# A change to a kernel

A Trainium2 kernel in Tile. Each change is traced through the code before it is run; then its result is given, and at the end why.

## The inputs

From the reference program:

~~~python
D_MODEL = 1024
BATCH = 1
SEQ = 512
DEPTH = 2
CHUNK = 64
N_META = 16
PAD_FRONT = 128 - N_META
Q_BLOCK = 128
NORM_EPS = 1e-6
NEG_INF = -1e30
A_HEADS = 8
A_DIM = 64
IDX_HEADS = 8
IDX_DIM = 64
IDX_SCALE = (IDX_DIM ** -0.5) * (IDX_HEADS ** -0.5)
TOPK_MAX = 256
B_HEADS = 4
B_DK = 64
B_DV = 128
GLA_GATE_RANK = 16
GLA_TAU = 16.0
C_HEADS = 4
C_DK = 64
C_DV = 128
ROPE_BASE = 10000.0
D_HEADS = 8
D_DIM = 64
REL_BUCKETS = 32
REL_MAX_DIST = 128
SPLIT_AB = (A_HEADS * A_DIM, A_HEADS * A_DIM, A_HEADS * A_DIM, A_HEADS * A_DIM,
            IDX_HEADS * IDX_DIM, IDX_DIM, IDX_HEADS,
            B_HEADS * B_DK, B_HEADS * B_DK, B_HEADS * B_DV, B_HEADS * B_DV, GLA_GATE_RANK)
SPLIT_CD = (C_HEADS * C_DK, C_HEADS * C_DK, C_HEADS * C_DV, C_HEADS * C_DV,
            D_HEADS * D_DIM, D_HEADS * D_DIM, D_HEADS * D_DIM, D_HEADS * D_DIM)
W_AB = sum(SPLIT_AB)
W_CD = sum(SPLIT_CD)
MIX_AB = A_HEADS * A_DIM + B_HEADS * B_DV
_drawn_inputs = setup_inputs
def setup_inputs(seed: int = 0) -> dict:
    key = jax.random.key(seed)
    ks = jax.random.split(key, 11)
    n_even = (DEPTH + 1) // 2
    n_odd = DEPTH // 2
    f32 = jnp.float32
    nrm = lambda k, shape, fan: jax.random.normal(k, shape, f32) * fan ** -0.5
    return {
        'x': jax.random.normal(ks[0], (BATCH, SEQ, D_MODEL), f32),
        'meta_tokens': jax.random.normal(ks[1], (N_META, D_MODEL), f32),
        'rel_bias': 0.1 * jax.random.normal(ks[2], (REL_BUCKETS, A_HEADS), f32),
        'norm_g': 1.0 + 0.02 * jax.random.normal(ks[3], (DEPTH, D_MODEL), f32),
        'final_g': 1.0 + 0.02 * jax.random.normal(ks[4], (D_MODEL,), f32),
        'w_in_ab': nrm(ks[5], (n_even, D_MODEL, W_AB), D_MODEL),
        'gla_gate_w2': nrm(ks[6], (n_even, GLA_GATE_RANK, B_HEADS * B_DK), GLA_GATE_RANK),
        'gla_gate_b': 0.1 * jax.random.normal(ks[7], (n_even, B_HEADS * B_DK), f32),
        'w_out_ab': nrm(ks[8], (n_even, MIX_AB, D_MODEL), MIX_AB),
        'w_in_cd': nrm(ks[9], (n_odd, D_MODEL, W_CD), D_MODEL),
        'w_out_cd': nrm(ks[10], (n_odd, MIX_CD, D_MODEL), MIX_CD),
    }
def setup_inputs(seed=0):
    import zlib
    import numpy as np
    out = dict(_drawn_inputs(seed))
    spreads = {}
    factors = {'rel_bias': 8.0, 'final_g': 2.876, 'gla_gate_b': 2.713}
    for name, (base, spread) in spreads.items():
        noise = np.random.default_rng([zlib.crc32(name.encode()), seed]).standard_normal(out[name].shape)
        drawn = base * np.exp(spread * noise) if base else spread * noise
        out[name] = __import__('jax').numpy.asarray(drawn.astype(out[name].dtype))
    for name, factor in factors.items():
        out[name] = (out[name] * factor).astype(out[name].dtype)
    return out
~~~

## The kernel

This version passes the check below. Parts that the changes do not touch are left out, as marked.

~~~python
import math
from contextlib import ExitStack
import concourse.bass as bass
import concourse.tile as tile
from concourse import mybir
from concourse.masks import make_identity
from concourse._compat import with_exitstack
F32 = mybir.dt.float32
F32R = mybir.dt.float32r
I32 = mybir.dt.int32
AF = mybir.ActivationFunctionType
ALU = mybir.AluOpType
AX = mybir.AxisListType
P = 128
DM = 1024
KT = DM // P
NMETA = 16
SEQ = 512
T = NMETA + SEQ
NB = SEQ // P
T0 = NMETA + 2 * P
EPS = 1e-6
NEG = -1e30
MARK = -3e38
TOPK = 128
IDX_SCALE = (64 ** -0.5) * (8 ** -0.5)
AQ, AK, AV, AG, IQ, IK, IW, BQ, BK, BV, BG, BA = (
    0, 512, 1024, 1536, 2048, 2560, 2624, 2632, 2888, 3144, 3656, 4168)
CQ, CK, CV, CG, DQ, DK, DV, DG = 0, 256, 512, 1024, 1536, 2048, 2560, 3072
WCOL = P
SROW = 656
G128 = [math.exp(128.0 * math.log(1.0 - 2.0 ** (-5 - h))) for h in range(4)]
def blk(b):
    return slice(NMETA + P * b, NMETA + P * (b + 1))
class Kernel:
    def __init__(self, ctx, tc, ins, out):
# ... lines 37 to 39 left out
        pool = lambda name, **k: ctx.enter_context(tc.tile_pool(name=name, bufs=1, **k))
# ... lines 41 to 54 left out
    def name(self, s):
        self.n += 1
        return f"{s}_{self.n}"
    def acc(self):
        t = self.pp.tile([P, 1024], F32, tag="acc", bufs=2, name=self.name("acc"))
        return t[:, 512 - T0:512 - T0 + T]
    def s(self):
        return self.pp.tile([P, 512], F32, tag=self.PS["s"][0], bufs=self.PS["s"][1], name=self.name("s"))
    def tr(self):
        return self.pp.tile([P, 512], F32, tag=self.PS["tr"][0], bufs=self.PS["tr"][1], name=self.name("tr"))
    def pv(self):
        return self.pp.tile([P, 512], F32, tag=self.PS["pv"][0], bufs=self.PS["pv"][1], name=self.name("pv"))
    def st(self, dt=F32):
        return self.wk.tile([P, T], dt, tag="st", bufs=self.ST, name=self.name("st"))
    def wt(self, dt=F32):
        return self.wk.tile([P, T], dt, tag="wt", bufs=self.WT, name=self.name("wt"))
    def pt(self, dt=F32):
        return self.wk.tile([P, 512], dt, tag="pt", bufs=self.PT, name=self.name("pt"))
    def vt(self, dt=F32):
        return self.wk.tile([P, 768], dt, tag="vt", bufs=8, name=self.name("vt"))
    def lt(self, dt=F32):
        return self.wk.tile([P, T], dt, tag="lt", bufs=8, name=self.name("lt"))
    def gv(self):
        return self.wk.tile([P, 512], F32, tag="gv", bufs=2, name=self.name("gv"))
    def gt(self):
        return self.wk.tile([P, T], F32, tag="gt", bufs=self.GT, name=self.name("gt"))
    def tiny(self, shape):
        return self.sm.tile(shape, F32, tag="tiny", bufs=12, name=self.name("tiny"))
    def mid(self, shape):
        return self.sm.tile(shape, F32, tag="mid", bufs=4, name=self.name("mid"))
    ST, WT, PT, GT = 10, 10, 8, 2
    RAW, WB = 5, 5
    WEVERY, WAHEAD, WPOOL = 1, 2, 4
    NL = (2, 5)
    LASTK = 4
    XL, XC, XN, XW, PW, PL = 2, 9, (0, 1, 1, 2), (1, 3, 6, 9, 12), 2, 1
    WARM = 46
    LAG = {"a": 5, "d": 6, "t": 3, "v": 5, "n": 9, "s": 6, "k": 13}
    TOPY = 3
    PS = {"s": ("x", 3), "tr": ("x", 3), "pv": ("y", 1)}
    UNITS = ((((0, 0), (1, 144)), (((0, 0, 144), (1, 0, 272)),)),
             (((2, 0),), (((2, 0, 400),),)),
             (((3, 0),), (((3, 0, 272),), ((3, 272, 528),))))
    def hi(self, out, src, scale=None):
        self.nc.scalar.activation(out, src, AF.Copy, scale=1.0 if scale is None else scale)
    def lo(self, out, src, hi, scale=None, eng=None):
        nc = self.nc
        h = hi.bitcast(F32)
        if scale is None:
            (eng or nc.vector).tensor_tensor(out, src, h, op=ALU.subtract)
        else:
            nc.vector.scalar_tensor_tensor(out, src, scale, h, op0=ALU.mult, op1=ALU.subtract)
    COMB = "ikw"
    HALVES = (slice(0, T0), slice(T0, T))
    def plan(self):
        tiles = []
        def add(src, *cols, halves=(0, 1)):
            tiles.extend((src, c, h) for c in cols for h in halves)
        add("w_in_ab", IQ, self.COMB, *(IQ + P * p for p in range(1, 4)))
        for word in self.L1.split():
            p = int(word[1:] or 0)
            if word[0] == "V":
                add("w_in_ab", *(AV + P * f for f in range(4)))
            elif word[0] == "G":
                add("w_in_ab", BQ + P * p, BK + P * p, *(c + P * h for h in (2 * p, 2 * p + 1) for c in (BV, BG)))
            elif word[0] == "A":
                add("w_in_ab", *(c + P * p for c in (AQ, AK, AG)))
        add("w_out_ab", *(P * f for f in range(KT)), halves=(1, 0))
        for word in self.L2.split():
            p = int(word[1:] or 0)
            if word[0] == "V":
                add("w_in_cd", *(DV + P * f for f in range(4)))
            elif word[0] == "R":
                add("w_in_cd", CQ + P * p, CK + P * p, *(c + P * h for h in (2 * p, 2 * p + 1) for c in (CV, CG)))
            elif word[0] == "S":
                add("w_in_cd", *(c + P * p for c in (DQ, DK, DG)))
        for n in range(2):
            add("w_out_cd", n, halves=[4, 5, 6, 7, 0, 1, 2, 3])
        return tiles
    def load(self):
        nc = self.nc
        if not self.tiles:
            return
        src, col, i = key = self.tiles.pop(0)
        raw = self.wp.tile([P, 512], F32, tag="raw", bufs=self.RAW, name=self.name("raw"))
# ... lines 140 to 142 left out
        else:
# ... lines 144 to 149 left out
            for at, lo, n in cols:
                nc.sync.dma_start(r[:, :, at:at + n], w[:, lo:lo + n].rearrange("(k p) c -> p k c", p=P))
        self.raws.append((key, raw))
    def split_next(self):
        nc = self.nc
        if not self.raws:
            return
        key, raw = self.raws.pop(0)
        wh = self.wp.tile([P, 512], F32R, tag="wh", bufs=self.WB, name=self.name("wh"))
        wl = self.wp.tile([P, 512], F32R, tag="wl", bufs=self.WB, name=self.name("wl"))
        if self.nw < self.PW:
            nc.gpsimd.tensor_scalar(wh, raw, 1.0, 1.0, op0=ALU.mult, op1=ALU.mult)
        else:
            self.hi(wh, raw)
        self.nw += 1
        pool = self.nw <= self.PL or self.nw * self.WPOOL % 8 < self.WPOOL
        self.lo(wl, raw, wh, eng=nc.gpsimd if pool else nc.vector)
        self.ready.append((key, wh, wl))
        self.load()
    def weights(self, *key):
        if not self.ready:
            self.split_next()
        k, wh, wl = self.ready.pop(0)
        assert k == key, (k, key)
        if key[0] == "w_out_cd":
            return wh, wl
        return [x.rearrange("p (k c) -> p k c", k=KT // 2) for x in (wh, wl)]
    def begin(self, src, col, xh, xl, frames=False, order=range(KT)):
# ... lines 178 to 181 left out
        if frames:
            a = self.pp.tile([P, 1024], F32, tag="acc", bufs=2, name=self.name("acc"))[:, :SEQ]
# ... lines 184 to 187 left out
        def products(ks, cols=None, tick=True):
            for k in ks:
                if ws[k // 4] is None:
                    ws[k // 4] = self.weights(src, col, k // 4)
                wh, wl = ws[k // 4]
                for i, (w, x) in enumerate(((wh, xh), (wh, xl), (wl, xh))):
                    for c in parts if cols is None else [cols]:
                        nc.tensor.matmul(a[:, c.start - c0:c.stop - c0], w[:, k % 4, :], x[:, k, c],
                                         start=k == order[0] and i == 0, stop=k == order[-1] and i == 2)
                if tick:
                    self.tick(1 if cols is None else (cols.stop - cols.start) / T)
        return a, products
    def project(self, *args, **kw):
        a, products = self.begin(*args, **kw)
        products(list(kw.get("order", range(KT))))
        return a
    def add(self, steps, wait=1, name=None):
        self.chains.append([self.now + wait, steps, name])
    def tick(self, n=1):
        self.owed += n
        while self.owed >= 1:
            self.owed -= 1
            self.now += 1
            if self.now % self.WEVERY == 0 and len(self.ready) < self.WAHEAD:
                self.split_next()
            due = [c for c in self.chains if c[0] <= self.now]
# ... lines 214 to 220 left out
    def wait(self, t):
        while self.now < t:
            yield t - self.now
    def finish(self, name=None):
        for _ in range(10000):
            if not any(name is None or c[2] == name for c in self.chains):
                return
            self.tick()
        raise AssertionError(name)
    def transpose(self, out, in_):
        n, p0 = in_.shape[0], in_.start_partition
        p0 = p0() if callable(p0) else p0
        self.nc.tensor.transpose(out, in_, self.ident[p0:p0 + n, p0:p0 + n])
    def consts(self):
        nc, ins = self.nc, self.ins
        nc.scalar.preload_act_table_set("natural_log_exp_and_others")
        self.ident = self.cp.tile([P, P], F32, name="ident")
# ... lines 238 to 241 left out
        self.one = self.cp.tile([P, 1], F32, name="one")
        nc.vector.memset(self.one, 1.0)
        self.eps = self.cp.tile([P, 1], F32, name="eps")
        nc.vector.memset(self.eps, EPS)
        self.gains = self.cp.tile([P, 18], F32, name="gains")
        self.g = self.gains[:, :16].rearrange("p (l k) -> p l k", l=2)
        self.gb = self.gains[:, 16:18]
    def late_consts(self):
        nc, ins = self.nc, self.ins
        def load(name, shape, src, dt=F32):
            t = self.cp.tile(shape, dt, name=name)
            nc.sync.dma_start(t, src, allow_slow_non_contiguous=True)
            return t
        self.ones = self.cp.tile([P, P], F32, name="ones")
        nc.gpsimd.memset(self.ones, 1.0)
        self.w2 = self.cp.tile([P, 256], F32, name="w2")
# ... lines 258 to 263 left out
        self.attm = [self.cp.tile([NMETA, NMETA], F32, name=f"attm{i}") for i in range(2)]
        for t in self.attm:
            nc.gpsimd.memset(t, 0.0)
        self.ptm = self.cp.tile([96, 512], F32R, name="ptm")
    def rstd(self, out, ms, n):
        nc = self.nc
        nc.scalar.activation(out, ms, AF.Ln, bias=self.eps[:out.shape[0], 0:1], scale=1.0 / n)
        nc.scalar.activation(out, out, AF.Exp, scale=-0.5)
    def load_x(self):
        nc, ins = self.nc, self.ins
        self.hh = self.big.tile([P, KT, T], F32R, tag="hh", name=self.name("hh"))
        self.hl = self.big.tile([P, KT, T], F32R, tag="hl", name=self.name("hl"))
# ... lines 276 to 293 left out
        def square(b):
            n = NMETA if b is None else P
            ss = self.tiny([P, 2])
            junk = self.wt()
            x0, x1 = xs[b]
            nc.scalar.activation(junk[:n, :512], x0[:n], AF.Square, accum_out=ss[:n, 0:1])
            junk = self.wt()
            nc.vector.scalar_tensor_tensor(junk[:n, :512], x1[:n], 1.0, x1[:n], op0=ALU.mult, op1=ALU.mult,
                                           accum_out=ss[:n, 1:2])
            nc.vector.tensor_tensor(ms[b][:n], ss[:n, 0:1], ss[:n, 1:2], op=ALU.add)
        def norm(b):
            n = NMETA if b is None else P
            x0, x1 = xs[b]
            r = ms[b][:n]
            self.rstd(r, r, DM)
            nc.vector.tensor_scalar(x0[:n], x0[:n], r, None, op0=ALU.mult)
            nc.gpsimd.tensor_scalar(x1[:n], x1[:n], r, 1.0, op0=ALU.mult, op1=ALU.mult)
        def turn(group, t0, k):
            tr = self.s()
            j, c = k // 4, slice(P * (k % 4), P * (k % 4 + 1))
            at = 0
            for b in group:
                n = NMETA if b is None else P
                self.transpose(tr[:, at:at + n], xs[b][j][:n, c])
                at += n
            g = self.g[:, 0, k:k + 1]
            c = slice(t0, t0 + at)
            self.hi(self.hh[:, k, c], tr[:, :at], scale=g)
            self.lo(self.hl[:, k, c], tr[:, :at], self.hh[:, k, c], scale=g)
# ... lines 323 to 349 left out
    def q_stack(self, a, scale):
        e, o = self.st(F32R), self.st(F32R)
        w = a.shape[1]
        off = T - w
        e, o = e[:, off:], o[:, off:]
        self.hi(e[0:64], a[0:64], scale)
        self.hi(o[64:128], a[64:128], scale)
        self.lo(e[64:128], a[0:64], e[0:64], scale)
        self.lo(o[0:64], a[64:128], o[64:128], scale)
        return e, o, off
    def k_stack(self, a):
        e, o, l = self.st(F32R), self.st(F32R), self.st(F32R)
        self.hi(e[0:64], a[0:64])
        self.hi(o[64:128], a[64:128])
        self.hi(e[64:128], a[0:64])
        self.hi(o[0:64], a[64:128])
        self.lo(l[0:64], a[0:64], e[0:64])
        self.lo(l[64:128], a[64:128], o[64:128])
        return e, o, l
    def qk(self, out, q, k, l, odd, qs, ks):
        nc = self.nc
        r = slice(64, 128) if odd else slice(0, 64)
        nc.tensor.matmul(out, q[:, qs], k[:, ks], start=True, stop=False)
        nc.tensor.matmul(out, q[r, qs], l[r, ks], start=False, stop=True)
    def qk_banks(self, banks, q, k, kl, odd, frames=False):
        at = 0
        for prods in banks:
            s = self.s()
            n = 0
            for b, k0, k1 in prods:
                qs = slice(P * b, P * (b + 1)) if frames else blk(b)
                self.qk(s[:, n:n + k1 - k0], q, k, kl, odd, qs, slice(k0, k1))
                n += k1 - k0
            yield s[:, :n], at, prods
            at += n
    def indexer(self, first, a):
        nc = self.nc
        w = "w_in_ab"
        e, o, _ = self.q_stack(first, 1.0)
        self.ba = self.lt()
        nc.vector.tensor_copy(self.ba[64:128], a[64:128])
        ik, ikl = self.st(F32R), self.st(F32R)
        self.hi(ik[0:64], a[0:64])
        self.hi(ik[64:128], a[0:64])
        self.lo(ikl[0:64], a[0:64], ik[0:64])
        self.lo(ikl[64:128], a[0:64], ik[0:64])
        self.iw = self.big.tile([P, NB, 8], F32, tag="iw", name="iw")
        self.score = [self.lt() for _ in range(NB)]
        self.add(self.index_weights(), self.LAG["v"])
        self.add(self.index_steps(0, (e, o), ik, ikl), self.LAG["s"])
        for p in range(1, 4):
            e, o, _ = self.q_stack(self.project(w, IQ + P * p, self.hh, self.hl, frames=True), 1.0)
            self.add(self.index_steps(p, (e, o), ik, ikl), self.LAG["s"], f"i{p}")
    def index_weights(self):
        tr = self.tr()
        for b in range(NB):
            self.transpose(tr[:, 64 * b:64 * b + 64], self.ba[64:128, blk(b)])
        self.nc.vector.tensor_copy(self.iw, tr[:, :256].rearrange("p (b c) -> p b c", b=NB)[:, :, 0:8])
        yield 1
# ... lines 409 to 429 left out
    def topk(self):
# ... lines 431 to 434 left out
        for r in range(TOPK // 8):
            for b in range(NB):
                nk = NMETA + P * (b + 1)
                sc = self.score[b][:, :nk]
                m8 = self.sm.tile([P, 8], F32, tag="m8", bufs=4, name=self.name("m8"))
# ... lines 440 to 448 left out
    def bias_steps(self):
        nc, ins = self.nc, self.ins
        rb = self.cp.tile([32, 8], F32, name="rb")
        nc.sync.dma_start(rb, ins["rel_bias"])
        oh = self.wt()
        oh2 = self.wt()
        nc.sync.dma_start(oh[:32, :512], ins["c_bucket"][:, :512])
        nc.sync.dma_start(oh2[:32, :SROW - 512], ins["c_bucket"][:, 512:])
        self.reps = []
        yield 8
        s1, s2 = self.s(), self.s()
        nc.tensor.matmul(s1[:8, :512], rb, oh[:32, :512], start=True, stop=True)
        nc.tensor.matmul(s2[:8, :SROW - 512], rb, oh2[:32, :SROW - 512], start=True, stop=True)
        r = self.wt()
        r2 = self.wt()
        nc.vector.tensor_copy(r[:8, :512], s1[:8, :512])
        nc.vector.tensor_copy(r2[:8, :SROW - 512], s2[:8, :SROW - 512])
        self.rows = self.dp.tile([8, SROW], F32, name="rows")
        nc.sync.dma_start(self.rows[:, :512], r[:8, :512])
        nc.sync.dma_start(self.rows[:, 512:], r2[:8, :SROW - 512])
        for h in range(8):
            t = self.dp.tile([P, SROW], F32, name=f"rep{h}")
            row = self.rows[h:h + 1, :]
            nc.sync.dma_start(t, bass.AP(tensor=row.tensor, offset=row.offset, ap=[[0, P], [1, SROW]]))
            self.reps.append(t)
        yield 1
    def strip(self, h):
        t = self.lt()
        row = self.reps[h][0:1, :]
        src = bass.AP(tensor=row.tensor, offset=row.offset + P - 1, ap=[[SROW - 1, P], [1, T]])
        self.nc.sync.dma_start(t, src)
        return t
    def values(self, src, col):
        nc = self.nc
        vh = [self.vt(F32R) for _ in range(NB)]
        vl = [self.vt(F32R) for _ in range(NB)]
        vm = self.wk.tile([96, 512], F32R, tag="vm", bufs=1, name=self.name("vm"))
        for t in vh + vl:
            nc.gpsimd.memset(t.rearrange("p (f c) -> p f c", f=4)[:, :, 64:128].bitcast(F32), 0.0)
        early = []
        if self.second:
            for f in range(2):
                a, products = self.begin(src, col + P * f, self.hh, self.hl)
                products(range(4), self.HALVES[0])
                if f == 0:
                    self.second()
                products(range(4, KT), self.HALVES[0])
                early.append((a, products))
            self.second = None
        for f in range(4):
            if f < len(early):
                a, products = early[f]
                products(range(KT), self.HALVES[1])
            else:
                a = self.project(src, col + P * f, self.hh, self.hl)
            v = self.wt()
            nc.scalar.copy(v, a)
            self.add(self.value_steps(f, v, vh, vl, vm), self.LAG["v"], f"v{f}")
        return vh, vl, vm
    def value_steps(self, f, v, vh, vl, vm):
# ... lines 509 to 514 left out
        for b in range(NB):
            self.transpose(t[:, P * b:P * (b + 1)], v[:, blk(b)])
        heads = lambda x: x[:, 192 * f:192 * f + 192].rearrange("p (o c) -> p o c", c=64)[:, 0:3:2, :]
        for b in range(NB):
            tb = t[:, P * b:P * (b + 1)].rearrange("p (o c) -> p o c", o=2)
# ... lines 520 to 529 left out
    def vcols(self, t, p, odd):
        return t[:, 192 * p + 64 * odd:192 * p + 64 * odd + P]
    def weights_meta(self, pm, g):
        t = self.tr()
        n = 2 * P
        for i in range(2):
            self.transpose(t[:32, P * i:P * (i + 1)], pm[:, 2 * g + i].rearrange("p o c -> p (o c)"))
        c = slice(n * g, n * (g + 1))
        self.hi(self.ptm[0:32, c], t[:32, :n])
        self.hi(self.ptm[64:96, c], t[:32, :n])
        self.lo(self.ptm[32:64, c], t[:32, :n], self.ptm[0:32, c])
    TILES = ((((0, 0, 2), (1, 1, 1)),), (((0, 2, 2), (1, 2, 2)), ((2, 2, 2), (3, 3, 1))))
    def weights_turned(self, w, bank):
# ... lines 543 to 553 left out
        for j, b0, nb in bank:
            parts.append((j, b0, nb, ph[:, at:at + P * nb], pl[:, at:at + P * nb]))
            at += P * nb
        return parts
    def weighted(self, o, parts, v, p, odd, first, last):
        nc = self.nc
        vh, vl, vm = v
        if first is not None:
            c = slice(2 * P * first, 2 * P * (first + 1))
            nc.tensor.matmul(o[:, c], vm[:, P * p:P * (p + 1)], self.ptm[:, c], start=True, stop=False)
        for i, (j, b0, nb, ph, pl) in enumerate(parts):
            dst = o[:, P * b0:P * (b0 + nb)]
            xh, xl = self.vcols(vh[j], p, odd), self.vcols(vl[j], p, odd)
            nc.tensor.matmul(dst, xh, ph, start=False, stop=False)
            nc.tensor.matmul(dst, xh, pl, start=False, stop=False)
            nc.tensor.matmul(dst, xl, ph, start=False, stop=last and i == len(parts) - 1)
    def pair(self, scores, pm, v, p, gates, tmp, lag, meta=None):
        ws, turned, at = {}, {}, {}
        o = None
        for word in self.PAIR.split():
            odd, u = int(word[1]), int(word[2])
            if word[0] == "S":
                yield from scores(odd, u, ws)
                at[odd, min(u, 1)] = self.now + lag
            elif word[0] == "M":
                yield from self.wait(max(at[0, u], at[1, u]))
                self.weights_meta(pm, u)
                yield 1
            elif word[0] == "T":
                yield from self.wait(at[odd, u])
                turned[odd, u] = []
                for bank in self.TILES[u]:
                    turned[odd, u] += self.weights_turned({b: ws[odd, b] for b in (2 * u, 2 * u + 1)}, bank)
                    at[odd, u] = self.now + self.LAG["t"]
                    yield 1
                for b in (2 * u, 2 * u + 1):
                    del ws[odd, b]
            elif word[0] == "P":
                yield from self.wait(at[odd, u])
                if o is None:
                    o = self.pv()
                self.weighted(o, turned.pop((odd, u)), v, p, odd, u if odd == 0 else None, odd == 1)
                yield 1
            elif word[0] == "L" and meta:
                yield from meta(odd)
        while not gates:
            yield 1
        self.nc.vector.tensor_tensor(tmp[:, NMETA:], o, gates[0][:, NMETA:], op=ALU.mult)
        if meta:
            yield from meta(2)
    PAIR = "S00 S10 S01 S11 S02 M00 T00 T10 S12 P00 P10 L00 M01 T01 L10 T11 P01 P11"
    def new_mix(self):
        self.mx = self.big.tile([P, KT, T], F32, tag="mx", name=self.name("mx"))
    def split_mix(self, ks, frames=False):
        c = slice(NMETA, T) if frames else slice(0, T)
        for f in ks:
            self.hi(self.mh[:, f, c], self.mx[:, f, c])
            self.lo(self.ml[:, f, c], self.mx[:, f, c], self.mh[:, f, c])
    def new_parts(self):
        return [self.big.tile([P, KT, T], F32R, tag=t, name=self.name(t)) for t in ("hh", "hl")]
    def gate(self, src, col, frames=False):
        nc = self.nc
        a = self.project(src, col, self.hh, self.hl, frames=frames)
        c = slice(T - a.shape[1], T)
        t, e = self.gt(), self.wt()
        nc.scalar.activation(e[:, c], a, AF.Exp, scale=-1.0)
        nc.scalar.copy(t[:, c], a)
        nc.scalar.activation(e[:, c], e[:, c], AF.Ln, bias=self.one[:, 0:1])
        nc.scalar.activation(e[:, c], e[:, c], AF.Exp, scale=-1.0)
        nc.gpsimd.tensor_tensor(t[:, c], t[:, c], e[:, c], op=ALU.mult)
        return t
    def values_a(self):
        self.va = self.values("w_in_ab", AV)
    def attention_a(self, p):
        w = "w_in_ab"
        strips = [self.strip(2 * p + odd) for odd in range(2)]
        qe, qo, _ = self.q_stack(self.project(w, AQ + P * p, self.hh, self.hl), 0.125)
        ke, ko, kl = self.k_stack(self.project(w, AK + P * p, self.hh, self.hl))
        gates = []
        if p > 1:
            self.finish(f"a{p - 2}")
        self.add(self.attention_steps(p, (qe, qo), (ke, ko), kl, strips, gates), self.LAG["s"], f"a{p}")
        gates.append(self.gate(w, AG + P * p))
    def attention_steps(self, p, qs, ks, kl, strips, gates):
        nc = self.nc
        v = self.va
        tmp = self.mx[:, p]
        lm = self.tiny([NMETA, 2, NMETA])
        pm = self.pmt()
        def scores(odd, u, ws):
            blocks, banks = self.UNITS[u]
            q, k, strip = qs[odd], ks[odd], strips[odd]
# ... lines 646 to 683 left out
        def meta(step):
            if step == 0:
                m2 = self.tiny([NMETA, 2])
                nc.vector.tensor_reduce(m2, lm, axis=AX.X, op=ALU.max)
                nc.vector.tensor_tensor(lm, lm, m2.unsqueeze(2).broadcast_to([NMETA, 2, NMETA]), op=ALU.subtract)
                nc.scalar.activation(lm, lm, AF.Exp)
                nc.vector.tensor_reduce(m2, lm, axis=AX.X, op=ALU.add)
                nc.vector.reciprocal(m2, m2)
                nc.vector.tensor_tensor(lm, lm, m2.unsqueeze(2).broadcast_to([NMETA, 2, NMETA]), op=ALU.mult)
            elif step == 1:
                t = self.tr()
                self.transpose(t[:32, :NMETA], lm.rearrange("p o c -> p (o c)"))
                pmm = self.sm.tile([96, NMETA], F32R, tag="pmm", bufs=2, name=self.name("pmm"))
                self.hi(pmm[0:32], t[:32, :NMETA])
                self.hi(pmm[64:96], t[:32, :NMETA])
                self.lo(pmm[32:64], t[:32, :NMETA], pmm[0:32])
                mm.append(pmm)
            else:
                t = self.tr()
                nc.tensor.matmul(t[:, :NMETA], v[2][:, P * p:P * (p + 1)], mm[0], start=True, stop=True)
                nc.vector.tensor_tensor(tmp[:, :NMETA], t[:, :NMETA], gates[0][:, :NMETA], op=ALU.mult)
            yield 1
        yield from self.pair(scores, pm, v, p, gates, tmp, self.LAG["a"], meta)
    def pmt(self):
        return self.sm.tile([P, NB, 2, NMETA], F32, tag="pm", bufs=2, name=self.name("pm"))
    def head_values(self, v):
        t = self.tr()
        for b in range(NB):
            self.transpose(t[:, P * b:P * (b + 1)], v[:, blk(b)])
        vt = self.gv()
        self.nc.scalar.copy(vt, t)
        t = self.tr()
        self.transpose(t[:NMETA, :P], v[:, :NMETA])
        vm = self.sm.tile([NMETA, P], F32, tag="vm", bufs=2, name=self.name("vm"))
        self.nc.scalar.copy(vm, t[:NMETA, :P])
        return vt, vm
    def heads(self, p, w, cv, cg, steps, name, frames):
        for h in range(2):
            head = 2 * p + h
            v = self.wt()
            self.nc.scalar.copy(v, self.project(w, cv + P * head, self.hh, self.hl))
            gates = []
            if head > 1:
                self.finish(f"{name}{head - 2}")
            self.add(steps(head, slice(64 * h, 64 * h + 64), v, gates), self.LAG["v"], f"{name}{head}")
            gates.append(self.gate(w, cg + P * head, frames=frames))
    def head_norm(self, src, n, center):
        nc = self.nc
        c = src.shape[1]
        bc = lambda x: x[:n, :c].unsqueeze(2).broadcast_to([n, c, P])
        out = self.wt()
        ov = out[:n, :c * P].rearrange("p (c e) -> p c e", c=c)
# ... lines 736 to 748 left out
        return out
    def gla(self, p):
        nc = self.nc
        w = "w_in_ab"
        a = self.acc()
        for c in (slice(0, T0), slice(T0, T)):
# ... lines 755 to 777 left out
        def stack(dst, a, h, e, scale):
            r = slice(64 * h, 64 * h + 64)
            v4 = lambda x, i: x[:, NMETA:].rearrange("p (b i c) -> p b i c", b=NB, i=2)[:, :, i, :]
            nc.gpsimd.memset(dst, 0.0)
            nc.vector.scalar_tensor_tensor(dst[0:64, :NMETA], a[r, :NMETA], scale, e[r, :NMETA],
                                           op0=ALU.mult, op1=ALU.mult)
            for i in range(2):
                nc.vector.scalar_tensor_tensor(v4(dst[64 * i:64 * i + 64], i), v4(a[r], i), scale, v4(e[r], i),
                                               op0=ALU.mult, op1=ALU.mult)
# ... lines 787 to 796 left out
        self.heads(p, w, BV, BG, lambda head, r, v, gates: self.gla_steps(
            head, r, v, gates, ep, qs[head % 2], ks[head % 2], kh[head % 2]), "g", False)
    def gla_steps(self, head, r, v, gates, ep, qs, ks, kh):
        nc = self.nc
        att = self.wt()[:, :512].rearrange("p (b c) -> p b c", b=NB)
# ... lines 802 to 834 left out
        for b in range(NB):
# ... lines 836 to 839 left out
            if b < NB - 1:
                c2 = slice(P * (b + 1), P * (b + 2))
                nc.vector.scalar_tensor_tensor(ss[0:64, c2], ss[64:128, c], ep[r, e0 + 64:e0 + 65],
                                               s[64:128, c], op0=ALU.mult, op1=ALU.add)
        yield self.LAG["s"]
        o = self.pv()
        ov = o.rearrange("p (b e) -> p b e", b=NB)
# ... lines 847 to 850 left out
        on = self.head_norm(ov, P, False)
        yield self.LAG["n"]
        while not gates:
            yield 1
        self.finish_head(4 + head, on, om, gates[0])
        yield 1
    def finish_head(self, f, on, om, gate):
        nc = self.nc
        t = self.tr()
        for b in range(NB):
            self.transpose(t[:, P * b:P * (b + 1)], on[:, P * b:P * (b + 1)])
        tmp = self.mx[:, f]
        nc.vector.tensor_tensor(tmp[:, NMETA:], t, gate[:, NMETA:], op=ALU.mult)
        if om is not None:
            t = self.tr()
            self.transpose(t[:, :NMETA], om[:NMETA, :P])
            nc.vector.tensor_tensor(tmp[:, :NMETA], t[:, :NMETA], gate[:, :NMETA], op=ALU.mult)
    def residual(self, f, r):
        nc, ins = self.nc, self.ins
# ... lines 870 to 883 left out
    def out_ab(self):
        nc, ins = self.nc, self.ins
        w = "w_out_ab"
        order = [4, 5, 6, 7, 0, 1, 2, 3]
        self.finish("a2")
        self.mh, self.ml = self.new_parts()
        self.split_mix(order[:-1])
# ... lines 891 to 893 left out
        halves = self.HALVES
        begin = lambda f: self.begin(w, P * f, self.mh, self.ml, order=order)
        def residual(f):
            self.add(self.residual(f, rx[f]), name=f"x{f}")
        def finish(f, a, cols):
            self.finish(f"x{f}")
            nc.vector.tensor_tensor(self.h[f][:, cols], a[:, cols], rx[f][:, cols], op=ALU.add)
            q = sq if f == 0 else rx[f]
            nc.scalar.activation(q[:, cols], self.h[f][:, cols], AF.Square)
            if 0 < f < KT - 2:
                nc.gpsimd.tensor_tensor(sq[:, cols], sq[:, cols], q[:, cols], op=ALU.add)
        two = []
        for f in range(2):
            residual(f)
            two.append(begin(f))
            two[f][1](order[:-1])
        self.finish("a3")
        self.split_mix(order[-1:])
        for f in range(2):
            two[f][1](order[-1:])
            finish(f, two[f][0], slice(0, T))
        residual(2)
        for f in range(2, KT - 2):
            residual(f + 1)
            a, products = begin(f)
            products(order)
            finish(f, a, slice(0, T))
        residual(KT - 1)
        self.finish()
        rs = self.st()
        two = {f: begin(f) for f in (KT - 2, KT - 1)}
        def norm(i):
            c = halves[i]
            n = self.s()[:, :c.stop - c.start]
            for j, x in enumerate((sq, rx[KT - 2], rx[KT - 1])):
                nc.tensor.matmul(n, self.ones, x[:, c], start=j == 0, stop=j == 2)
            self.rstd(rs[:, c], n, DM)
            for k in range(KT):
                t = self.wt()
                nc.vector.scalar_tensor_tensor(t[:, c], self.h[k][:, c], self.g[:, 1, k:k + 1], rs[:, c],
                                               op0=ALU.mult, op1=ALU.mult)
                self.hi(self.mh[:, k, c], t[:, c])
                self.lo(self.ml[:, k, c], t[:, c], self.mh[:, k, c], eng=nc.gpsimd if k in self.NL else nc.vector)
        for i, c in enumerate(halves):
            for f, (a, products) in two.items():
# ... lines 939 to 941 left out
                products(order[4:], c)
                finish(f, a, c)
        self.hh, self.hl = self.mh, self.ml
        self.res = [[self.dp.tile([P, 512], F32, name=f"res{b}{n}") for n in range(2)] for b in range(NB)]
        self.add(self.residual_out())
        self.second = lambda: norm(1)
    def residual_out(self):
        nc = self.nc
        for n in range(2):
            for b in range(NB):
                t = self.tr()
                for j in range(4):
                    self.transpose(t[:, P * j:P * (j + 1)], self.h[4 * n + j][:, blk(b)])
                r = self.wt()
                nc.scalar.copy(r[:, :512], t)
                nc.sync.dma_start(self.res[b][n], r[:, :512])
                yield 0 if b % 2 == 0 else 1
# ... lines 959 to 972 left out
    def tables(self):
        nc, ins = self.nc, self.ins
        self.cos, self.sin = self.lt(), self.lt()
        nc.sync.dma_start(self.cos, ins["c_cos"])
        nc.sync.dma_start(self.sin, ins["c_sin"])
    def retention(self, p):
        nc, ins = self.nc, self.ins
        w = "w_in_cd"
        q = self.rotary(self.project(w, CQ + P * p, self.hh, self.hl, frames=True), 1.0)
        k = self.rotary(self.project(w, CK + P * p, self.hh, self.hl), 0.125)
        qx = self.st()
        nc.vector.tensor_tensor(qx[:, :512].rearrange("p (b c) -> p b c", b=NB),
                                q.rearrange("p (b c) -> p b c", b=NB),
                                self.xi[:, p:p + 1, :].broadcast_to([P, NB, P]), op=ALU.mult)
        kz, kzm = self.wt(), self.mid([NMETA, P])
        self.add(self.key_steps(p, k, kz, kzm), self.LAG["k"])
        self.heads(p, w, CV, CG, lambda head, r, v, gates: self.retention_steps(
            head, r, v, gates, q, k, qx, kz, kzm), "r", True)
    def key_steps(self, p, k, kz, kzm):
        nc = self.nc
        t = self.tr()
        for b in range(NB):
            self.transpose(t[:, P * b:P * (b + 1)], k[:, blk(b)])
        for h in range(2):
            tv = t.rearrange("p (b h c) -> p b h c", b=NB, h=2)[:, :, h, :]
            kv = kz[:, :512].rearrange("p (b h c) -> p b h c", b=NB, h=2)[:, :, h, :]
            nc.scalar.activation(kv, tv, AF.Copy, scale=self.zeta[:, 0, 2 * p + h:2 * p + h + 1])
        t = self.tr()
        self.transpose(t[:NMETA, :P], k[:, :NMETA])
        for h in range(2):
            nc.scalar.activation(kzm[:, 64 * h:64 * h + 64], t[:NMETA, 64 * h:64 * h + 64], AF.Copy,
                                 scale=self.zeta[:NMETA, 1, 2 * p + h:2 * p + h + 1])
        yield 1
    def retention_steps(self, head, r, v, gates, q, k, qx, kz, kzm):
        nc = self.nc
        vt, vm = self.head_values(v)
        yield 1
        h = head % 2
        d = r
        s = self.s()
        sv = s.rearrange("p (b c) -> p b c", b=NB)
        for b in range(NB):
            nc.tensor.matmul(sv[:, b], k[r, blk(b)], q[r, P * b:P * (b + 1)], start=True, stop=True)
        att = self.wt()
        av = att[:, :512].rearrange("p (b c) -> p b c", b=NB)
        nc.vector.tensor_tensor(av, sv, self.dmat[:, head:head + 1, :].broadcast_to([P, NB, P]), op=ALU.mult)
        yield 1
        s = self.s()
        nc.tensor.matmul(s[:64, 384:512], kzm[:, d], vm, start=True, stop=True)
        for b in range(NB - 1):
            nc.tensor.matmul(s[:64, P * b:P * (b + 1)], kz[:, P * b + 64 * h:P * b + 64 * h + 64],
                             vt[:, P * b:P * (b + 1)], start=True, stop=True)
        ss = self.st()
        nc.vector.tensor_copy(ss[r, 0:P], s[:64, 384:512])
        for b in range(NB - 1):
            nc.vector.scalar_tensor_tensor(ss[r, P * (b + 1):P * (b + 2)], ss[r, P * b:P * (b + 1)],
                                           G128[head], s[:64, P * b:P * (b + 1)], op0=ALU.mult, op1=ALU.add)
        yield self.LAG["s"]
        o = self.pv()
        ov = o.rearrange("p (b e) -> p b e", b=NB)
        for b in range(NB):
            c = slice(P * b, P * (b + 1))
            nc.tensor.matmul(ov[:, b], av[:, b], vt[:, c], start=True, stop=False)
            nc.tensor.matmul(ov[:, b], qx[r, c], ss[r, c], start=False, stop=True)
        on = self.head_norm(ov, P, True)
        yield self.LAG["n"]
        while not gates:
            yield 1
        self.finish_head(head, on, None, gates[0])
        yield 1
    def values_d(self):
        self.vd = self.values("w_in_cd", DV)
    def stick(self, p):
        w = "w_in_cd"
        qe, qo, _ = self.q_stack(self.project(w, DQ + P * p, self.hh, self.hl, frames=True), 0.125)
        ke, ko, kl = self.k_stack(self.project(w, DK + P * p, self.hh, self.hl))
        gates = []
        if p > 1:
            self.finish(f"d{p - 2}")
        self.add(self.stick_steps(p, (qe, qo), (ke, ko), kl, gates), self.LAG["s"], f"d{p}")
        gates.append(self.gate(w, DG + P * p, frames=True))
    def stick_steps(self, p, qs, ks, kl, gates):
        nc = self.nc
        pm = self.pmt()
        def scores(odd, u, ws):
# ... lines 1058 to 1084 left out
            yield 1
        yield from self.pair(scores, pm, self.vd, p, gates, self.mx[:, 4 + p], self.LAG["d"])
    def out_cd(self):
        nc, ins = self.nc, self.ins
        order = [4, 5, 6, 7, 0, 1, 2, 3]
        self.finish("r2")
        self.finish("d3")
        self.mh, self.ml = self.new_parts()
        self.split_mix(order[:-1], True)
# ... lines 1094 to 1096 left out
        ss = self.cp.tile([P, NB, 2], F32, name="ss")
        ys = {}
        for n in range(2):
            rs = []
            for b in range(NB):
                r = self.wt()[:, :512]
                nc.sync.dma_start(r, self.res[b][n])
                rs.append(r)
            if n == 0:
                accs = [self.pp.tile([P, 1024], F32, tag="acc", bufs=2, name=self.name("acc")) for _ in range(2)]
# ... lines 1107 to 1110 left out
            def products(b, k):
                if k not in ws:
                    ws[k] = self.weights("w_out_cd", n, k)
                wh, wl = ws[k]
                for i, (m, x) in enumerate(((self.mh, wh), (self.mh, wl), (self.ml, wh))):
                    nc.tensor.matmul(o[b], m[:, k, blk(b)], x, start=k == order[0] and i == 0,
                                     stop=k == order[-1] and i == 2)
            def sums(b):
                y, junk = ys[b, n], self.pt()
                nc.vector.tensor_tensor(y, o[b], rs[b], op=ALU.add)
                nc.scalar.activation(junk, y, AF.Square, accum_out=ss[:, b, n:n + 1])
            last = KT - self.LASTK if n else KT
            for k in order[:last]:
                if n == 0 and k == order[-1]:
                    self.finish()
                    self.split_mix([k], True)
                for b in range(NB):
# ... lines 1128 to 1139 left out
                r = self.tiny([P, 1])
                nc.scalar.activation(r, ss[:, b, 1:2], AF.Ln, bias=ss[:, b, 0:1], scale=1.0 / DM)
                nc.scalar.activation(r, r, AF.Exp, scale=-0.5)
                y = ys[b, 1]
                nc.vector.scalar_tensor_tensor(y, y, r, gf[1], op0=ALU.mult, op1=ALU.mult)
                nc.sync.dma_start(self.out[0, P * b:P * (b + 1), 512:], y)
                y = ys[b, 0]
                nc.scalar.activation(y, y, AF.Copy, scale=r)
                nc.sync.dma_start(self.out[0, P * b:P * (b + 1), :512], y)
    L1, L2 = "V G0 G1 D A0 A1 A2 A3", "V S0 S1 R0 S2 S3 R1"
    def play(self, parts, run):
        for p in parts.split():
            run[p[0]](*(int(x) for x in p[1:]))
    def run(self):
        nc = self.nc
        self.consts()
        with self.tc.manual_schedule(engines={e.engine for e in (nc.tensor, nc.vector, nc.scalar, nc.gpsimd)}):
            a, b = self.load_x()
        self.late_consts()
        self.add(self.bias_steps())
        self.indexer(a, b)
        self.new_mix()
        run = {"G": self.gla, "V": self.values_a, "D": lambda: self.finish("topk"), "A": self.attention_a}
        self.play(self.L1, run)
        self.out_ab()
        self.new_mix()
        self.tables()
        run = {"V": self.values_d, "S": self.stick, "R": self.retention}
        self.play(self.L2, run)
        self.out_cd()
@with_exitstack
def hybrid_trunk_kernel(ctx: ExitStack, tc: tile.TileContext, ins, out):
    Kernel(ctx, tc, ins, out).run()
def _constants():
    import numpy as np
# ... lines 1175 to 1193 left out
    c["c_cos"] = np.ascontiguousarray(np.tile(cos, (4, 1)))
# ... lines 1195 to 1205 left out
_INS = ["x", "meta_tokens", "rel_bias", "norm_g", "final_g", "w_in_ab", "gla_gate_w2", "gla_gate_b",
        "w_out_ab", "w_in_cd", "w_out_cd"]
def kernel(**inputs):
# ... lines 1209 to 1216 left out
    for name, a in {**given, **_constants()}.items():
        arrays[f"in_{name}_dram"] = a
        aps[name] = nc.dram_tensor(f"in_{name}_dram", a.shape, _mybir.dt.from_np(a.dtype), kind="ExternalInput").ap()
    out = nc.dram_tensor("out_0_dram", (1, SEQ, DM), F32, kind="ExternalOutput").ap()
# ... lines 1221 to 1225 left out
~~~

## The check

Each version is built for the chip and then run in the instruction-level simulator with its race detector on. The run must end, and the outputs must be finite and agree with the reference within bounds. A version can fail by a data race, a semaphore race, a deadlock, NaN or inf, wrong values, a read of memory that it has not written, or a refusal by the build. The simulator fills memory that was never written with NaN and refuses most reads of bytes that still belong to an earlier tile. Tile gives a tile its slot at its first write; tiles of one tag take their slots in the order in which the code first writes them, while other ready work may be reordered; a deadlock over slots is found when the kernel is built. The race detector takes semaphore waits and drains, with what follows from them, as order. Queue order serves between TensorE's matmuls and transposes, except in the row-tile case below; on another engine it does not order a compute instruction's write after an earlier compute instruction's read, whatever the distance. It also counts as data races, when nothing orders them, two engines on one PSUM bank and 32-partition quadrant, reads included; two matmuls from different row tiles of one tiling mode into one bank and quadrant; and two Pool instructions in which different Q7 cores both read or both write the same 16 partitions, the cores being counted from each operand's start partition. A wait on an engine's compute instruction covers its earlier compute instructions. Most reads of SBUF or PSUM bytes last written under another tensor's name are refused, padding included.

## Change 1, to the kernel above

~~~diff
--- before.py
+++ after.py
@@ -84,12 +84,12 @@
         return self.sm.tile(shape, F32, tag="mid", bufs=4, name=self.name("mid"))
     ST, WT, PT, GT = 10, 10, 8, 2
     RAW, WB = 5, 5
-    WEVERY, WAHEAD, WPOOL = 1, 2, 4
+    WEVERY, WAHEAD, WPOOL = 1, 2, 3
     NL = (2, 5)
     LASTK = 4
-    XL, XC, XN, XW, PW, PL = 2, 9, (0, 1, 1, 2), (1, 3, 6, 9, 12), 2, 1
+    XL, XC, XN, XW, PW, PL = 2, 9, (0, 1, 1, 2), (1, 4, 7, 10, 13), 2, 1
     WARM = 46
-    LAG = {"a": 5, "d": 6, "t": 3, "v": 5, "n": 9, "s": 6, "k": 13}
+    LAG = {"a": 5, "d": 6, "t": 1, "v": 4, "n": 9, "s": 6, "k": 17}
     TOPY = 3
     PS = {"s": ("x", 3), "tr": ("x", 3), "pv": ("y", 1)}
     UNITS = ((((0, 0), (1, 144)), (((0, 0, 144), (1, 0, 272)),)),
@@ -118,7 +118,9 @@
             elif word[0] == "G":
                 add("w_in_ab", BQ + P * p, BK + P * p, *(c + P * h for h in (2 * p, 2 * p + 1) for c in (BV, BG)))
             elif word[0] == "A":
-                add("w_in_ab", *(c + P * p for c in (AQ, AK, AG)))
+                add("w_in_ab", AQ + P * p, AK + P * p)
+            elif word[0] == "C":
+                add("w_in_ab", AG + P * p)
         add("w_out_ab", *(P * f for f in range(KT)), halves=(1, 0))
         for word in self.L2.split():
             p = int(word[1:] or 0)
@@ -601,7 +603,7 @@
         self.nc.vector.tensor_tensor(tmp[:, NMETA:], o, gates[0][:, NMETA:], op=ALU.mult)
         if meta:
             yield from meta(2)
-    PAIR = "S00 S10 S01 S11 S02 M00 T00 T10 S12 P00 P10 L00 M01 T01 L10 T11 P01 P11"
+    PAIR = "S00 S10 S01 S11 S02 M00 T00 T10 S12 P00 P10 M01 T01 L00 T11 L10 P01 P11"
     def new_mix(self):
         self.mx = self.big.tile([P, KT, T], F32, tag="mx", name=self.name("mx"))
     def split_mix(self, ks, frames=False):
@@ -624,6 +626,7 @@
         return t
     def values_a(self):
         self.va = self.values("w_in_ab", AV)
+        self.gates_a = {}
     def attention_a(self, p):
         w = "w_in_ab"
         strips = [self.strip(2 * p + odd) for odd in range(2)]
@@ -633,7 +636,9 @@
         if p > 1:
             self.finish(f"a{p - 2}")
         self.add(self.attention_steps(p, (qe, qo), (ke, ko), kl, strips, gates), self.LAG["s"], f"a{p}")
-        gates.append(self.gate(w, AG + P * p))
+        self.gates_a[p] = gates
+    def gate_a(self, p):
+        self.gates_a[p].append(self.gate("w_in_ab", AG + P * p))
     def attention_steps(self, p, qs, ks, kl, strips, gates):
         nc = self.nc
         v = self.va
@@ -985,10 +990,11 @@
                                 q.rearrange("p (b c) -> p b c", b=NB),
                                 self.xi[:, p:p + 1, :].broadcast_to([P, NB, P]), op=ALU.mult)
         kz, kzm = self.wt(), self.mid([NMETA, P])
-        self.add(self.key_steps(p, k, kz, kzm), self.LAG["k"])
+        turned = []
+        self.add(self.key_steps(p, k, kz, kzm, turned), self.LAG["k"])
         self.heads(p, w, CV, CG, lambda head, r, v, gates: self.retention_steps(
-            head, r, v, gates, q, k, qx, kz, kzm), "r", True)
-    def key_steps(self, p, k, kz, kzm):
+            head, r, v, gates, q, k, qx, kz, kzm, turned), "r", True)
+    def key_steps(self, p, k, kz, kzm, turned):
         nc = self.nc
         t = self.tr()
         for b in range(NB):
@@ -1002,8 +1008,9 @@
         for h in range(2):
             nc.scalar.activation(kzm[:, 64 * h:64 * h + 64], t[:NMETA, 64 * h:64 * h + 64], AF.Copy,
                                  scale=self.zeta[:NMETA, 1, 2 * p + h:2 * p + h + 1])
-        yield 1
-    def retention_steps(self, head, r, v, gates, q, k, qx, kz, kzm):
+        turned.append(True)
+        yield 1
+    def retention_steps(self, head, r, v, gates, q, k, qx, kz, kzm, turned):
         nc = self.nc
         vt, vm = self.head_values(v)
         yield 1
@@ -1017,6 +1024,8 @@
         av = att[:, :512].rearrange("p (b c) -> p b c", b=NB)
         nc.vector.tensor_tensor(av, sv, self.dmat[:, head:head + 1, :].broadcast_to([P, NB, P]), op=ALU.mult)
         yield 1
+        while not turned:
+            yield 1
         s = self.s()
         nc.tensor.matmul(s[:64, 384:512], kzm[:, d], vm, start=True, stop=True)
         for b in range(NB - 1):
@@ -1146,7 +1155,7 @@
                 y = ys[b, 0]
                 nc.scalar.activation(y, y, AF.Copy, scale=r)
                 nc.sync.dma_start(self.out[0, P * b:P * (b + 1), :512], y)
-    L1, L2 = "V G0 G1 D A0 A1 A2 A3", "V S0 S1 R0 S2 S3 R1"
+    L1, L2 = "V G0 G1 D A0 A1 C0 C1 A2 A3 C2 C3", "V S0 S1 R0 S2 S3 R1"
     def play(self, parts, run):
         for p in parts.split():
             run[p[0]](*(int(x) for x in p[1:]))
@@ -1159,7 +1168,8 @@
         self.add(self.bias_steps())
         self.indexer(a, b)
         self.new_mix()
-        run = {"G": self.gla, "V": self.values_a, "D": lambda: self.finish("topk"), "A": self.attention_a}
+        run = {"G": self.gla, "V": self.values_a, "D": lambda: self.finish("topk"), "A": self.attention_a,
+               "C": self.gate_a}
         self.play(self.L1, run)
         self.out_ab()
         self.new_mix()
~~~

### Trace

1. Hunks in order.
 - `WPOOL` 4→3: which weight splits put the `wl` subtract on Pool. `XW` becomes `(1, 4, 7, 10, 13)`. `LAG`: t 3→1, v 5→4, k 13→17.
 - `plan`: word A lists AQ and AK only; a new word C lists AG.
 - `PAIR`: L00 and L10 move later, M01 and T01 move ahead of L00.
 - `values_a` makes `self.gates_a`; `attention_a` stores its list there; new `gate_a` projects AG and appends (tags acc, gt, wt).
 - `retention`: a `turned` list passes to `key_steps`, which appends, and to `retention_steps`, which waits on it (kz, kzm).
 - `L1` becomes `V G0 G1 D A0 A1 C0 C1 A2 A3 C2 C3`; the run table gains C.

2. Weight order. `assert k == key` demands that `plan` and the calls agree. For A0, `plan` gives AQ and AK, halves 0 and 1; `attention_a(0)` projects `AQ + P * p`, then `AK + P * p`. A1 is the same with 128 added. C0 gives AG+0, and `gate_a(0)` projects `AG + P * p`. The last L1 words, A3 then C3, give AQ+384, AK+384, AG+384, and the `w_out_ab` tiles follow. `D` adds no tile. The order matches throughout.

3. Does a chain wait for a gate that is never appended? `pair` ends with `while not gates: yield 1`. `attention_a(2)` calls `self.finish("a0")`, and C0 has run by then. A3 calls `finish("a1")` after C1. `out_ab` calls `finish("a2")` and later `finish("a3")`, both after C3. `gates_a` is made in V, the first word. The appended list is the object that the chain closed over. No chain starves.

4. Chain overlap. A projection ticks once for each of 8 k, so a1 is added 16 ticks after a0 instead of about 24. Let a0 be added at 0: a1 is added at 16, C0 ends at 24, C1 at 32. a0 starts at 6. The yields inside `scores` are left out; at one per bank, S00 to S02 take 6 ticks, M00 falls near 13, P00 near 18, M01 near 23, P01 near 30, and the last multiply near 31. These are estimates.

5. Does a1 overwrite `self.ptm` before a0 reads it? This is one tile for all pairs, so emission order decides the values. a0's P00 reads columns 0:256 some 5 to 7 ticks after its M00; a1's M00 comes 16 ticks after a0's M00. M01 to P01 spans T01 (2 banks), L00, T11 (2 banks) and L10, about 7 ticks, again below 16. Within one pair the new order still puts M00 before P00 and M01 before P01, and P00 stays before M01. A pause at the gate comes after both P reads. a3 is added at least 16 ticks after a2, with a1 finished before it. On the estimated ticks no column is replaced early.

6. Can the single `pv` slot, `("y", 1)`, jam? o0 is released by the multiply with `gates[0]`. The gate is appended at 24, before a0 reaches the multiply near 31, and a1's first write of o1 is near 34. Should the unseen yields shift that, the gate needs acc, weights, gt and wt, none of which is produced by o1, and ready work may go ahead of the blocked matmul. For a2 and a3 the same spacing applies: C2 ends 24 ticks after a2 is added. No cycle is visible here.

7. Gate slots. `gt` has two. C0 and C1 follow g2 and g3, whose chains need only their own gates. C2 takes a slot after `finish("a0")` has emitted the last read of C0's gate, and C3 does so after `finish("a1")`. At most two a-gates are live.

8. Other tags. `st` has 10: two q tiles and three k tiles per pair make 10 for a0 and a1. A2's writes start at 32, while a0's score reads end near 18, so their releases are already emitted. Strips use `lt`: four scores plus two pairs of strips make 8, and A2's strips replace a0's, read by then.
 The tile that `scores` fills and the one that `weights_turned` fills are left out. If the weights sit in `wt` (10), a0 has four left (blocks 2 and 3 of both heads) when a1 adds its first four, then C0's `e` makes 9, with S02 following while T01 frees two. The estimate peaks at about 10 and does not exceed the tag. The unseen tags and yields leave a residual deadlock risk, not a shown fault.

9. `PAIR` data. L00 computes `lm`, and L10 transposes it and appends `pmm`; L00 still precedes L10, and `meta(2)`, which reads `mm[0]`, comes last. The M words read `pm`, not `lm`, so moving M01 before L00 changes no operand. For stick pairs `meta` is None and the L words do nothing; their M, T and P order is also kept: T01 before P01, T11 before P11.

10. Is `kz` read before it is written? The chain r0 is added after one projection (8) with lag 4, so it starts at 12 and reaches its third step at 14, while `key_steps` runs at 17. Without a guard kz and kzm would be read unwritten. The line `while not turned:` stands ahead of `nc.tensor.matmul(s[:64, 384:512], kzm[:, d], vm, ...)` and the kz matmuls. `turned.append(True)` follows both kz and both kzm writes. The loop yields before taking `self.s()`, so no new PSUM bank is held. The key chain is due by ticks alone and `finish` ticks, so it runs. Each p has its own list, and both heads share it properly. Closed by that loop.

11. Lag v of 4: `index_weights` starts at 4 and `index_steps` at 6, so `iw` is still written first. `value_steps` are emitted before any a or d chain's P word. Lag t of 1 brings a P word closer; the matmul's dependence on ph and pl is tracked from tile accesses, so Tile places the wait.

12. `WPOOL` 3: `self.nw * 3 % 8 < 3` picks Pool for three splits in eight; operands are SBUF tiles raw, wh, wl, legal for Pool. The Trainium skill's PSUM page bars GpSimd from PSUM, and no PSUM operand enters here. `XW` is consumed in left-out lines of `load_x` under `manual_schedule`; its positions cannot be traced, but `weights` calls `split_next` when nothing is ready, so a late split only delays. The gate's own engine mix is unchanged: its PSUM reads are on ScalarE and its Pool multiply uses SBUF.

13. Weighing. The riskiest new access is the earlier retention read of kz and kzm, closed by `while not turned`. Next is the tighter a0/a1 overlap on `ptm` and on the wt, x and y slots; the tick count keeps the reads ahead, with some uncertainty from hidden yields. No certain fault was found. The forecast is a pass, with a slot deadlock as the leading alternative.

Verdict before the run: it passes the check (chance of passing: 80 in 100).

### Result

The version passed the check.

## Why change 1 passed

A near version read memory that it had not written, or went out of bounds:

~~~text
RuntimeError: Attempt to read data for sbuf tensor mid_1205_6369 (id: 919) accessed memory that's potentially conflicting with
  - mid_907_4701 (line 84, id: 692)
~~~

From that version to this one:

~~~diff
--- before.py
+++ after.py
@@ -991,8 +991,9 @@
                                 self.xi[:, p:p + 1, :].broadcast_to([P, NB, P]), op=ALU.mult)
         kz, kzm = self.wt(), self.mid([NMETA, P])
-        self.add(self.key_steps(p, k, kz, kzm), self.LAG["k"])
+        turned = []
+        self.add(self.key_steps(p, k, kz, kzm, turned), self.LAG["k"])
         self.heads(p, w, CV, CG, lambda head, r, v, gates: self.retention_steps(
-            head, r, v, gates, q, k, qx, kz, kzm), "r", True)
-    def key_steps(self, p, k, kz, kzm):
+            head, r, v, gates, q, k, qx, kz, kzm, turned), "r", True)
+    def key_steps(self, p, k, kz, kzm, turned):
         nc = self.nc
         t = self.tr()
@@ -1008,6 +1009,7 @@
             nc.scalar.activation(kzm[:, 64 * h:64 * h + 64], t[:NMETA, 64 * h:64 * h + 64], AF.Copy,
                                  scale=self.zeta[:NMETA, 1, 2 * p + h:2 * p + h + 1])
-        yield 1
-    def retention_steps(self, head, r, v, gates, q, k, qx, kz, kzm):
+        turned.append(True)
+        yield 1
+    def retention_steps(self, head, r, v, gates, q, k, qx, kz, kzm, turned):
         nc = self.nc
         vt, vm = self.head_values(v)
@@ -1023,4 +1025,6 @@
         nc.vector.tensor_tensor(av, sv, self.dmat[:, head:head + 1, :].broadcast_to([P, NB, P]), op=ALU.mult)
         yield 1
+        while not turned:
+            yield 1
         s = self.s()
         nc.tensor.matmul(s[:64, 384:512], kzm[:, d], vm, start=True, stop=True)
~~~

The easiest break was the read of `kzm` and `kz` in `retention_steps`. The change sets lag k to 17 and v to 4. Counting from `self.add(self.key_steps(...), self.LAG["k"])`, the key chain is due at 17. Head 0's chain is added after one projection of 8 ticks, so it is due at 12, and two `yield 1` later, at 14, it reaches the matmul on `kzm`. With the old lags the key chain was due at 13 and that matmul at 15, so the lags alone kept the order.

The passing version puts `while not turned:` before `s = self.s()`, and `turned.append(True)` after the last `kzm` write. The read is therefore emitted after the writes, and Tile then tracks the dependence. The loop holds no new PSUM tile while it waits.

The near version differs only by this guard. Its message refuses a read of `mid_1205_6369` over bytes of `mid_907_4701`. `kzm` comes from `self.mid([NMETA, P])`, so the tile read is likely a `kzm` whose writes had not yet been emitted; the message does not say which pair. The rule comes from the check: most reads of bytes last written under another tensor's name are refused. The body of `tick` is left out, but the counts fit the message.

On a chip. No chip run of this version is shown, and a pass in the simulator leaves that open.

The trace in hindsight. Step 10 decided it: it counted 14 against 17 and found the guard, and the near run bears that out. Step 8 has one false number: "A2's writes start at 32" is said of `st`, but A2's AQ projection takes ticks 32 to 40, so its first `q_stack` write comes near 40; only the strip loads are issued at 32. The conclusion stands. Step 2 misstates the end of `L1`: the last words are A3, C2, C3, so AG+256 comes between AK+384 and AG+384; `plan` and `play` read the same string, so the order still matches. Steps 4 to 6 rested on estimated yields inside `scores`, and step 8 on a guessed tag for the weights. The pass settles that neither the gate order nor the slots deadlock in this build, and that the `ptm` order gives right values in this run.

To carry over. When a change retunes the delays of chains that hand a tile to each other, count the emission tick of the write and of the first read; if the read comes first, look for a flag set after the last write and awaited before that read.
